# A change to a kernel

A Trainium2 kernel in raw Bass. Each change is traced through the code before it is run; then its result is given, and at the end why.

## The inputs

From the reference program:

~~~python
D_MODEL = 1024
BATCH = 1
SEQ = 256
DEPTH = 2
N_MIXERS = 2
D_FF = 2816
HG_HEADS = 8
HG_KEY = D_MODEL // HG_HEADS
HG_VAL = D_MODEL // HG_HEADS
HG_CHUNK = 64
FOX_HEADS = 16
FOX_HEAD_DIM = D_MODEL // FOX_HEADS
Q_BLOCK = 128
N_HG_LAYERS = (DEPTH + 1) // 2
N_FOX_LAYERS = DEPTH // 2
EPS = 1e-6
MASK_VALUE = -1e30
MIN_GATE = 1e-30
N_A_LAYERS = DEPTH // 2
N_B_LAYERS = DEPTH - N_A_LAYERS
CONV_WIDTH = 3
N_HEADS = 16
N_KV_GROUPS = 4
HEADS_PER_GROUP = N_HEADS // N_KV_GROUPS
HEAD_DIM = D_MODEL // N_HEADS
N_BRANCH = 3
CMP_BLOCK = 32
CMP_STRIDE = 16
CMP_HIDDEN = 2 * HEAD_DIM
SLC_BLOCK = 64
N_SELECT = 16
WINDOW = 512
N_BUCKETS = 32
MAX_EXACT = N_BUCKETS // 2
MAX_DISTANCE = 4096
NEG = -1e30
BIG = 1e30
_drawn_inputs = setup_inputs
def setup_inputs(seed=0):
    out = dict(first_inputs(seed))
    for name, value in second_inputs(seed + 1).items():
        if name != "x":
            out[name + "_2"] = value
    return out
def setup_inputs(seed=0):
    import zlib
    import numpy as np
    out = dict(_drawn_inputs(seed))
    spreads = {}
    factors = {'fox_q_norm_g': 5.418,
     'fox_k_norm_g': 6.003,
     'ffn1_norm_2': 5.656,
     'ffn2_norm_2': 8.0,
     'attn_q_norm_2': 8.0,
     'kv_norm_2': 8.0,
     'k_norm_2': 8.0,
     'cmp_pe_k_2': 8.0,
     'cmp_pe_v_2': 27.456,
     'rel_bias_2': 4.354}
    for name, (base, spread) in spreads.items():
        noise = np.random.default_rng([zlib.crc32(name.encode()), seed]).standard_normal(out[name].shape)
        drawn = base * np.exp(spread * noise) if base else spread * noise
        out[name] = __import__('jax').numpy.asarray(drawn.astype(out[name].dtype))
    for name, factor in factors.items():
        out[name] = (out[name] * factor).astype(out[name].dtype)
    return out
~~~

## The kernel

This version passes the check below. Parts that the changes do not touch are left out, as marked.

~~~python
from contextlib import ExitStack
import numpy as np
import concourse.bass as bass
import concourse.mybir as mybir
from concourse.alu_op_type import AluOpType as ALU
ACT = mybir.ActivationFunctionType
AX = mybir.AxisListType
F32 = mybir.dt.float32
F32R = mybir.dt.float32r
I32 = mybir.dt.int32
P = 128
D = 1024
KT = D // P
T = 256
NT = T // P
# ... lines 16 to 18 left out
CW = 512
# ... lines 20 to 24 left out
DH = 64
GROUPS = 4
CMP_BLOCK, CMP_STRIDE = 32, 16
# ... lines 28 to 34 left out
G_NORM = 0
G_FFN1, G_MIX, G_FFN2 = 48, 64, 80
G_KV = 96
G_CONV = 104
G_LB = 128
G_FOXQ, G_FOXK, G_NSAQ, G_KN = 136, 137, 138, 139
# ... lines 41 to 44 left out
S_HGRN, S_FOX, S_CONV, S_KV, S_NSA = 1, 4, 7, 9, 11
S_FFN = [0, 2, 3, 5, 6, 8, 10, 12]
FFN_GAIN = [G_NORM, G_NORM + 16, G_NORM + 24, G_NORM + 40, G_FFN1, G_FFN2, G_FFN1 + 8, G_FFN2 + 8]
N0 = [sum(CHUNKS[k] for k in STAGES[:s]) for s in range(len(STAGES))]
N_ALL = sum(CHUNKS[k] for k in STAGES)
U = [0, 1, 3, 4, 5, 7, 8, 9, 11, 12, 13, 14, 16]
# ... lines 51 to 66 stand in the diff
hg_zero hg_sig hg_k hg_silu hg_f hg_mm hg_kq hg_pt hg_pa hg_v hg_silu_g hg_gg hg_pv hg_sq hg_rec hg_root hg_out
fx_set fx_gain fx_z fx_ln fx_lf fx_nct fx_nct_turned fx_cc fx_v fx_g fx_sig fx_sc fx_s fx_m fx_exp fx_turned fx_pt fx_pv
fx_scaled fx_gated
# ... lines 70 to 80 left out
    def wait_ge(self, sem, value):
        if value > self.met.get(sem.name, 0):
            self.e.wait_ge(sem, value)
            self.met[sem.name] = value
# ... lines 85 to 95 left out
        self.xt_hi_ = sb("xt_hi_", [P, KT, T], F32R)
        self.xt_lo_ = sb("xt_lo_", [P, KT, T], F32R)
        self.xg = sb("xt_full", [P, 2, CW])
# ... lines 99 to 108 left out
        self.ident = sb("ident", [P, P])
        self.gains = sb("gains", [P, G_ROWS])
        self.rstd_ = sb("rstd_", [P, NT])
        self.diag_ = sb("diag_", [P, NT, P])
# ... lines 113 to 121 left out
        self.bank = [self.ps(f"bank{t}") for t in range(2)]
        self.accs = [self.ps(f"acc{i}") for i in range(4)]
        self.tr = [self.ps(f"tr{i}") for i in range(2)]
# ... lines 125 to 142 left out
    def piece(self, tile, n, half, k=None):
# ... lines 144 to 175 left out
        self.cv_yy = self.area(2048, KT, T)
# ... lines 177 to 252 left out
def sp_program(g, sp):
    def chunk(n):
# ... lines 255 to 257 left out
        for half in range(2):
            sp.wait_ge(g.w_lo, 8 * (n - 1) + 4 * half + 4)
# ... lines 260 to 285 left out
    for t in range(NT):
        for half in range(2):
            cols = slice(half * CW, (half + 1) * CW)
            sp.wait_ge(g.x_new, 4 * X[-1] + 2 * t + half + 1)
# ... lines 290 to 301 stand in the diff
    for f in range(2 if feature_major else 1):
        c = slice((2 * t + f) * P, (2 * t + f + 1) * P)
# ... lines 304 to 311 stand in the diff
                mm(o, wh[:, par, k, c], g.xt_hi_[:, k, :], start=first, stop=False)
                mm(o, wh[:, par, k, c], g.xt_lo_[:, k, :], start=False, stop=False)
                last = mm(o, wl[:, par, k, c], g.xt_hi_[:, k, :], start=False, stop=end)
            else:
                o = out[:, 0:w]
                mm(o, g.xt_hi_[:, k, tok], wh[:, par, k, 0:w], start=first, stop=False)
                mm(o, g.xt_hi_[:, k, tok], wl[:, par, k, 0:w], start=False, stop=False)
                last = mm(o, g.xt_lo_[:, k, tok], wh[:, par, k, 0:w], start=False, stop=end)
    last.then_inc(g.prod, 1)
def act_split(g, act, n, half, k=None):
# ... lines 322 to 324 left out
    act.wait_ge(g.prod, 2 * (n - 2) + 2)
    w = g.source[n][1]
    raw = g.raw[:, half, :, 0:w] if k is None else g.raw[:, half, k, 0:w]
    act.e.activation(g.piece(g.wh, n, half, k), raw, ACT.Copy).then_inc(g.w_hi, 4 if k is None else 1)
def dve_split(g, dve, n, half, k=None):
# ... lines 330 to 334 left out
    dve.e.tensor_tensor(g.piece(g.wl, n, half, k), raw, g.piece(g.wh, n, half, k).bitcast(F32),
                        ALU.subtract).then_inc(g.w_lo, 4 if k is None else 1)
# ... lines 337 to 348 left out
def x_tile(g, t, k):
    return g.x[:, t, k * P:(k + 1) * P]
def pe_wait_x(g, pe, s, t, half):
    before = s - 2 if s > 0 and STAGES[s - 1] == "kv" else s - 1
    if s == 0:
        pe.wait_ge((g.x_in0, g.x_in1)[t], 16)
    elif STAGES[before] == "ffn":
        pe.wait_ge(g.x_new, 4 * X[before] + 2 * t + half + 1)
    else:
        pe.wait_ge(g.x_new, 4 * X[before] + 2 * half + t + 1)
def act_wait_x(g, act, s, t, half):
    before = s - 2 if s > 0 and STAGES[s - 1] == "kv" else s - 1
    if s == 0:
        act.wait_ge((g.x_in0, g.x_in1)[t], 16)
    elif STAGES[before] == "ffn":
# ... lines 364 to 386 stand in the diff
        act_wait_x(g, act, s, t, half)
        act.wait_ge(g.squares, 4 * s + 2 * t + half)
        act.e.activation(g.sq[:], g.x[:, t, half * CW:(half + 1) * CW], ACT.Square,
                         accum_out=g.sums[:, t, half:half + 1]).then_inc(g.squares, 1)
def act_root(g, act, s, t):
    act.wait_ge(g.ms, 2 * s + t + 1)
# ... lines 393 to 460 stand in the diff
            ins.then_inc(g.turned, 1)
def act_turn_o(g, act, u, n):
    for t in range(NT):
        for half in range(2):
# ... lines 465 to 478 stand in the diff
            if c:
                pe.wait_ge(g.x_new, 4 * X[s] + t + 1)
            pe_product(g, pe, n + c, t, g.bank[t], u, both=both)
# ... lines 482 to 484 left out
def dve_out(g, dve, s, n):
    for c in range(2):
        def read(t):
            cols = slice(c * CW, (c + 1) * CW)
            dve.wait_ge(g.prod, 2 * (n + c) + t + 1)
            dve.e.tensor_tensor(g.x[:, t, cols], g.bank[t][:], g.x[:, t, cols], ALU.add).then_inc(g.x_new, 1)
        elementwise_chunk(g, dve, dve_split, n + c, read)
def pe_ffn(g, pe, f, slot=None, chunks=1):
# ... lines 493 to 497 left out
    def turn(c):
        if c == 0 and f == 0:
            pe.wait_ge(g.other_gains, 1)
        for t in range(NT):
            pe.wait_ge(g.h, 22 * f + 2 * c + t + 1)
        pe.wait_ge(g.ht_lo, 12 * f + c)
        for i in range(FC // P):
            for t in range(NT):
                at = i * NT + t
                ins = pe.e.transpose(g.tr[0][:, at * P:(at + 1) * P], g.h_[:, t, i * P:(i + 1) * P], g.ident[:])
        ins.then_inc(g.h_turned, 1)
# ... lines 509 to 566 left out
def act_ffn(g, act, f, slot=None, first=None, loads=None, chunks=1):
# ... lines 568 to 578 left out
    def turn(c):
        act.wait_ge(g.h_turned, 12 * f + c + 1)
        used_out(c)
        act.e.activation(g.hth[:], g.tr[0][:].rearrange("p (i n) -> p i n", n=P), ACT.Copy).then_inc(g.ht_hi, 1)
    for c in range(NCH):
        def read(t):
            act.wait_ge(g.prod, 2 * (n0 + c) + t + 1)
            act.wait_ge(g.rstd, 2 * s + t + 1)
            act.wait_ge(g.h, 22 * f + 2 * (c - 1) + t + 1)
            act.e.activation(g.silu_[:, t, :], g.bank[t][:, 0:FC], ACT.Silu,
                             scale=g.rstd_[:, t:t + 1]).then_inc(g.silu, 1)
        if c:
            act.wait_ge(g.landed_out, 16 * (m_of(f, c - 1) + 1))
            used_out(c - 1)
# ... lines 593 to 599 stand in the diff
        act.wait_ge(g.landed_out, 16 * (m_of(f, c) + 1))
        act.e.activation(g.oh[:, i], g.raw_out[:, i], ACT.Copy).then_inc(g.wo_hi, 1)
        act.wait_ge(g.h_turned, 12 * f + c + i + 1)
        act.e.activation(g.hth[:, i * NT:(i + 1) * NT], g.tr[i][:, 0:T].rearrange("p (i n) -> p i n", n=P),
                         ACT.Copy).then_inc(g.ht_hi, 1)
# ... lines 605 to 611 stand in the diff
                            ALU.subtract).then_inc(g.ht_lo, 1)
    for c in range(NCH):
        def read(t):
            dve.wait_ge(g.silu, 22 * f + 2 * c + t + 1)
            dve.wait_ge(g.h_turned, 12 * f + c)
            dve.wait_ge(g.rstd, 2 * s + t + 1)
            dve.e.scalar_tensor_tensor(g.h_[:, t, :], g.bank[t][:, FC:2 * FC], g.rstd_[:, t:t + 1], g.silu_[:, t, :],
                                       ALU.mult, ALU.mult).then_inc(g.h, 1)
        if c:
            dve.wait_ge(g.wo_hi, 2 * m_of(f, c - 1) + 2)
# ... lines 622 to 628 stand in the diff
        dve.e.tensor_tensor(g.ol[:, i], g.raw_out[:, i], g.oh[:, i].bitcast(F32), ALU.subtract).then_inc(g.wo_lo, 1)
        dve.wait_ge(g.ht_hi, 12 * f + c + i + 1)
        pair = slice(i * NT, (i + 1) * NT)
        dve.e.tensor_tensor(g.htl[:, pair], g.tr[i][:, 0:T].rearrange("p (i n) -> p i n", n=P),
                            g.hth[:, pair].bitcast(F32), ALU.subtract).then_inc(g.ht_lo, 1)
    for t in range(NT):
        for half in range(2):
            cols, a = slice(half * CW, (half + 1) * CW), 2 * t + half
            dve.wait_ge(g.acc, 4 * f + a + 1)
            dve.e.scalar_tensor_tensor(g.x[:, t, cols], g.accs[a][:], 0.5, g.x[:, t, cols], ALU.mult,
                                       ALU.add).then_inc(g.x_new, 1)
def pool_conv(g, pool):
    for i in range(4):
        pool.wait_ge(g.x_new, 4 * X[S_CONV - 1] + i + 1)
    pool.e.memset(g.cv_uu[:, :, 0:2], 0.0).then_inc(g.cv_zero, 1)
def pe_conv(g, pe):
# ... lines 645 to 658 left out
    pe_out(g, pe, S_CONV, U_CONV_Z, n0 + 6, both=True)
def act_conv(g, act):
    n0 = N0[S_CONV]
    act_turn_x(g, act, S_CONV)
    for c in range(6):
        def read(t):
            if c < 2:
                n = 2 * c + t
                act.wait_ge(g.prod, 2 * (n0 + c) + t + 1)
                act.e.activation(g.cv_uu[:, 2 * n:2 * n + 2, 2:], g.bank[t][:].rearrange("p (f n) -> p f n", f=2),
                                 ACT.Copy).then_inc(g.cv_c, 1)
        elementwise_chunk(g, act, act_split, n0 + c, read)
# ... lines 671 to 681 stand in the diff
            n = 2 * (c % 2) + t
            pair, banked = slice(2 * n, 2 * n + 2), g.bank[t][:].rearrange("p (f n) -> p f n", f=2)
            if c in (2, 3):
                dve.wait_ge(g.prod, 2 * (n0 + c) + t + 1)
                dve.wait_ge(g.cv_c, n + 1)
                dve.wait_ge(g.cv_zero, 1)
                dve.e.tensor_tensor(u[:, pair, 2:], banked, u[:, pair, 2:], ALU.mult).then_inc(g.cv_u, 1)
                dve.wait_ge(g.cv_u, n + 1)
                for k in range(2 * n, 2 * n + 2):
                    tap = [g.gains[:, G_CONV + j * KT + k:G_CONV + j * KT + k + 1] for j in range(3)]
                    at = dve.step(dve.e.tensor_scalar(y[:, k], u[:, k, 0:T], tap[0], None, ALU.mult))
                    dve.wait_ge(g.own_dve, at)
                    at = dve.step(dve.e.scalar_tensor_tensor(y[:, k], u[:, k, 1:T + 1], tap[1], y[:, k], ALU.mult, ALU.add))
                    dve.wait_ge(g.own_dve, at)
                    dve.e.scalar_tensor_tensor(y[:, k], u[:, k, 2:T + 2], tap[2], y[:, k], ALU.mult,
                                               ALU.add).then_inc(g.cv_y, 1)
            elif c in (4, 5):
                dve.wait_ge(g.prod, 2 * (n0 + c) + t + 1)
                dve.wait_ge(g.cv_y, 2 * n + 2)
# ... lines 701 to 709 stand in the diff
        pool.wait_ge(g.x_new, 4 * X[S_HGRN - 1] + i + 1)
    pool.e.memset(g.hg_scores[:], 0.0).then_inc(g.hg_zero, 1)
# ... lines 712 to 784 left out
def act_hgrn(g, act):
# ... lines 786 to 788 left out
    def step(i):
# ... lines 790 to 793 left out
        for tile in range(NT if level == 7 else 1):
# ... lines 795 to 798 left out
            if level == 7:
                act.e.activation(pt[0:m, grp, tile].rearrange("p (h n) -> p h n", h=4)[:, :, m:],
                                 acc[0:m, 0:4 * m].rearrange("p (h n) -> p h n", h=4), ACT.Copy).then_inc(g.hg_pa, 1)
            else:
                act.e.activation(pt[:, grp, 2], acc[:], ACT.Copy).then_inc(g.hg_pa, 1)
    def values(grp, t):
# ... lines 805 to 807 left out
        act.e.activation(g.sq[:], g.accs[a][:], ACT.Square).then_inc(g.hg_sq, 1)
# ... lines 809 to 813 left out
    for c in range(8):
        def read(t):
            i = c % 2
            n = 2 * i + t
            act.wait_ge(g.prod, 2 * (n0 + c) + t + 1)
            src = g.bank[t][:].rearrange("p (f n) -> p f n", f=2)
            if c < 2:
                act.e.activation(g.prods[1][:, 2 * n:2 * n + 2], src, ACT.Sigmoid).then_inc(g.hg_sig, 1)
                act.e.activation(g.hg_kk[:, 2 * n:2 * n + 2], src, ACT.Sigmoid, scale=-1.0).then_inc(g.hg_sig, 1)
            elif c < 4:
                act.e.activation(g.hg_qq[:, 2 * n:2 * n + 2], src, ACT.Silu).then_inc(g.hg_silu, 1)
            elif c < 6:
                act.e.activation(g.hg_vv[:, t, i * CW:(i + 1) * CW], g.bank[t][:], ACT.Copy).then_inc(g.hg_v, 1)
# ... lines 827 to 831 left out
    act_turn_o(g, act, U_HGRN_O, n0 + 8)
    act_out(g, act, n0 + 8)
# ... lines 834 to 840 stand in the diff
        hs = slice(4 * grp, 4 * grp + 4)
        m = 2 ** (level - 1) if level else 0
        if level < 8:
            dve.wait_ge(g.hg_mm, hg_mm_at(i, 1))
        if level == 0:
            dve.wait_ge(g.hg_f, 4)
            dve.e.tensor_tensor(qq[:, hs], qq[:, hs], prods[1][:, hs], ALU.mult).then_inc(g.hg_kq, 1)
        elif level < 8:
# ... lines 849 to 862 left out
            dve.e.tensor_tensor(half(qq[:, hs], 1), half(qq[:, hs], 1), other(0), ALU.mult).then_inc(g.hg_kq, 1)
        if level <= 6:
            for tile in range(NT):
# ... lines 866 to 869 left out
                dve.e.copy_predicated(
                    pt[:, grp, tile].rearrange("p (h n) -> p h n", h=4), mask,
                    g.accs[2 * ((i + 1) % 2) + tile][:].rearrange("p (h n) -> p h n", h=4)).then_inc(g.hg_pt, 1)
    sums = g.small[:, 0, 0:2].rearrange("p a n -> p (a n)")[:, 0:16]
    ms, r = g.small[:, 0, 2], g.small[:, 0, 3]
# ... lines 875 to 928 left out
        ins = pe.e.transpose(g.tr[t][:, i * P:(i + 1) * P], src(i), g.ident[:])
    ins.then_inc(g.hr_turned, 1)
def act_turn_heads(g, act, j, dst, gain):
    act.wait_ge(g.hr_turned, j + 1)
    act.e.activation(dst, g.tr[j % 2][:].rearrange("p (i n) -> p i n", i=4), ACT.Copy,
                     scale=g.gains[:, gain:gain + 1]).then_inc(g.hr_done, 1)
# ... lines 935 to 943 left out
def dve_head_squares(g, dve, j, heads):
    t = j % 2
    ss, ms = (g.small[:, t, i, 0:heads] for i in range(2))
# ... lines 947 to 954 left out
        ins = dve.e.tensor_tensor(o, src.rearrange("p (h d) -> p h d", h=heads),
                                  g.small[:, j % 2, 2, 0:heads].unsqueeze(2).to_broadcast([P, heads, DH]), ALU.mult)
# ... lines 957 to 986 left out
def pe_fox(g, pe):
    n0, u = N0[S_FOX], U[S_FOX]
    pe_turn_x(g, pe, S_FOX)
    turn = lambda j: pe_turn_heads(g, pe, J_FOX + j, lambda i: g.fx_tmp[
# ... lines 991 to 1006 left out
        ins = mm(o, lo[:, k], g.xt_hi_[:, k, :], start=False, stop=(k == KT - 1))
# ... lines 1008 to 1072 left out
def act_fox(g, act):
# ... lines 1074 to 1077 left out
    def turn(j):
        c = j // 2
        dst, gain = (g.fx_qt, G_FOXQ) if c < 2 else (g.fx_kt, G_FOXK)
        act_turn_heads(g, act, J_FOX + j, dst[:, 4 * (c % 2):4 * (c % 2) + 4, (j % 2) * P:(j % 2 + 1) * P], gain)
# ... lines 1082 to 1092 left out
    act.wait_ge(g.own_act, act.step(act.e.activation(e, e, ACT.Exp, scale=-1.0)))
# ... lines 1094 to 1101 left out
    def turn_p(i):
# ... lines 1103 to 1106 left out
        act.e.activation(g.fx_ptb[:, i % 2, 0:n], g.tr[0][:, 0:n], ACT.Copy).then_inc(g.fx_pt, 1)
    slot = fx_slots(scores, turn_p, lambda i: None, lambda: None)
    for c in range(4, 8):
        def read(t):
            i = c % 2
            act.wait_ge(g.prod, 2 * (n0 + c) + t + 1)
            if c < 6:
                act.e.activation(g.fx_vv[:, t, i * CW:(i + 1) * CW], g.bank[0][:], ACT.Copy).then_inc(g.fx_v, 1)
                return
            cols = g.fx_gate[:, t, i * CW:(i + 1) * CW]
            if i == 0:
                act.e.activation(cols, g.bank[0][:], ACT.Copy).then_inc(g.fx_g, 1)
                return
            if t == 0:
                act.wait_ge(g.fx_g, 2)
                for tile in range(NT):
                    first = g.fx_gate[:, tile, 0:CW]
                    act.e.activation(first, first, ACT.Sigmoid).then_inc(g.fx_sig, 1)
            act.e.activation(cols, g.bank[0][:], ACT.Sigmoid).then_inc(g.fx_g, 1)
        if c == 5:
            act.wait_ge(g.fx_nct_turned, 1)
            act.e.activation(g.fx_ccb, g.tr[0][:, 0:NT * FOX_HEADS].rearrange("p (t h) -> p t h", t=NT), ACT.Copy,
                             scale=-1.0).then_inc(g.fx_cc, 1)
        elementwise_chunk(g, act, act_split, n0 + c, read, (lambda j: slot((c - 5) * 2 * KT + j)) if c >= 5 else None,
                          by_tile=c >= 5)
    act_turn_o(g, act, U_FOX_O, n0 + 8)
    act_out(g, act, n0 + 8)
# ... lines 1134 to 1140 stand in the diff
    for c in range(4):
        def read(t):
            j = 2 * c + t
# ... lines 1144 to 1154 left out
    dve.e.scalar_tensor_tensor(z, z, 0.0, e, ALU.min, ALU.subtract).then_inc(g.fx_lf, 1)
# ... lines 1156 to 1167 left out
    def normalise():
# ... lines 1169 to 1171 left out
        for t in range(NT):
            for half in range(2):
                r = g.fx_den[:, t, 8 * half:8 * half + 8].unsqueeze(2).to_broadcast([P, 8, DH])
                dve.e.tensor_tensor(tmp[:, t, half * CW:(half + 1) * CW].rearrange("p (h d) -> p h d", h=8),
                                    g.accs[2 * t + half][:].rearrange("p (h d) -> p h d", h=8), r,
                                    ALU.mult).then_inc(g.fx_scaled, 1)
    slot = fx_slots(scores, lambda i: None, lambda i: None, normalise)
    for c in range(4, 8):
        def read(t):
            if c < 7:
                return
            for half in range(2):
# ... lines 1184 to 1189 left out
                dve.e.tensor_tensor(tmp[:, t, cols], tmp[:, t, cols], g.fx_gate[:, t, cols],
                                    ALU.mult).then_inc(g.fx_gated, 1)
        if c == 5:
            dve.wait_ge(g.fx_lf, 1)
            dve.wait_ge(g.own_dve, dve.step(dve.e.tensor_scalar(z, z, -1.0, None, ALU.mult)))
            dve.wait_ge(g.fx_set, 2)
            dve.e.tensor_tensor_scan(g.fx_nc[0:H], g.fx_ones[0:H], z, 0.0, ALU.mult, ALU.add).then_inc(g.fx_nct, 1)
# ... lines 1197 to 1200 left out
def act_kv_loads(g, act):
    t = g.t
    for i in range(4):
        act.wait_ge(g.x_new, 4 * X[S_FFN[5] - 1] + i + 1)
# ... lines 1205 to 1210 left out
def pool_kv(g, pool):
    for i in range(4):
        pool.wait_ge(g.x_new, 4 * X[S_FFN[5] - 1] + i + 1)
# ... lines 1214 to 1218 left out
def pool_cmp_bias(g, pool):
    pool.wait_ge(g.tb_in, 16 * (P // COPIES))
    pool.wait_ge(g.kv_set, 2)
    for t in range(NT):
        first = T - P * t + CMP_BLOCK - 1 - P
        n = (T - 1 - first) // CMP_STRIDE + 1
        pool.e.tensor_copy(g.cb[:, t, :, 0:n], g.tb[:, :, first:first + CMP_STRIDE * (n - 1) + 1:CMP_STRIDE]
                           ).then_inc(g.kv_cb, 1)
def pe_bias_slot(g, pe, j):
# ... lines 1228 to 1233 stand in the diff
def act_bias_slot(g, act, j):
    if j == 8:
        act.wait_ge(g.kv_rows_mm, 1)
        act.e.activation(g.rows[0:NSA_HEADS], g.accs[0][0:NSA_HEADS, :], ACT.Copy).then_inc(g.kv_rows, 1)
        act.wait_ge(g.kv_rows, 1)
        act.e.dma_start(g.bias_rows.rearrange("c h w -> h c w"),
                        g.rows[0:NSA_HEADS].unsqueeze(1).to_broadcast([NSA_HEADS, COPIES, REL_W])).then_inc(g.bias_wrote, 16)
# ... lines 1241 to 1269 left out
        ins = pe.e.matmul(o, g.w1[rows, i], b[rows, :, b0:b0 + n, i % 16], start=(i == 0), stop=(i == CMP_BLOCK - 1))
    if i == CMP_BLOCK - 1:
        ins.then_inc(g.kv_hidden, 1)
def act_kv(g, act):
    n0 = N0[S_KV]
    act_turn_x(g, act, S_KV)
    for c in range(3):
        def read(t):
            j = 2 * (c - 1) + t
            if c == 0:
                act.wait_ge(g.prod, 2 * n0 + t + 1)
                act.wait_ge(g.bias_wrote, 16)
                act.e.activation(g.kv0[:, 2 * t:2 * t + 2], g.bank[t][:].rearrange("p (f n) -> p f n", f=2),
                                 ACT.Copy).then_inc(g.kv_kv0, 1)
# ... lines 1284 to 1286 left out
            act.wait_ge(g.prod, 2 * (n0 + c) + t + 1)
            act.e.activation(g.vv[:, c - 1, t, :, 0:DH], g.bank[t][:, GROUPS * DH:CW].rearrange("p (g d) -> p g d", g=GROUPS),
                             ACT.Copy).then_inc(g.kv_vv, 1)
            act_head_rms(g, act, J_KV + j, g.bank[t][:, 0:GROUPS * DH], GROUPS)
# ... lines 1291 to 1297 stand in the diff
            if c == 0:
                return
            if j >= 2:
# ... lines 1301 to 1303 left out
        if c == 0:
            dve.wait_ge(g.kv_kv0, 2)
            for i in range(2):
                col = g.gains[:, G_PE + 16 * i:G_PE + 16 * i + 16].unsqueeze(1).to_broadcast([P, GROUPS * T // 16, 16])
                dve.e.tensor_tensor(g.blk[i].rearrange("p g (n j) -> p (g n) j", j=16),
                                    g.kv0.rearrange("p g (n j) -> p (g n) j", j=16), col, ALU.add).then_inc(g.kv_blk, 1)
# ... lines 1310 to 1316 stand in the diff
    elif j == 21:
        pe.wait_ge(g.kv_gelu, 2)
        for kv in range(2):
            for gr in range(GROUPS):
                i = kv * GROUPS + gr
                ins = pe.e.matmul(g.accs[0][0:n, i * DH:(i + 1) * DH], g.hid[:, kv, gr * n:(gr + 1) * n], g.w2[:, kv],
                                  start=True, stop=True)
        ins.then_inc(g.kv_out_mm, 1)
    elif j == 25:
        pe.wait_ge(g.kv_vc, 1)
        pe.wait_ge(g.kv_rows8, 1)
        pe.e.matmul(g.accs[1][:, 0:GROUPS * DH], g.rows8.rearrange("p h n -> p (h n)"),
# ... lines 1329 to 1369 left out
def dve_compress_slot(g, dve, j):
    n = NC_CMP
    if j == 21:
        ss, ms, r = (g.small[0:n, 0, i, 0:GROUPS] for i in range(3))
# ... lines 1374 to 1377 left out
        dve.wait_ge(g.own_dve, dve.step(dve.e.tensor_scalar(ms, ss, 1.0 / DH, EPS, ALU.mult, ALU.add)))
        dve.e.reciprocal(ss, ms).then_inc(g.kv_rec, 1)
# ... lines 1380 to 1383 left out
    elif j == 25:
# ... lines 1385 to 1387 left out
        for half in range(2):
            v4 = o.rearrange("p (g d) -> p g d", g=GROUPS)[:, 2 * half:2 * half + 2].unsqueeze(2).to_broadcast(
                [P, 2, 4, DH])
            dve.e.tensor_tensor(g.vcb[:, half].rearrange("p (g h d) -> p g h d", g=2, h=4), v4, mask,
                                ALU.mult).then_inc(g.kv_vcb, 1)
    elif j == 29:
        dve.wait_ge(g.kv_kct, 3)
        dve.e.scalar_tensor_tensor(
            g.kct2[0:DH, :, 1, 0:n], g.tr[1][0:DH, 0:GROUPS * NB_CMP].rearrange("p (g n) -> p g n", g=GROUPS)[:, :, 0:n],
            g.gains[0:DH, G_KN:G_KN + 1], g.kct2[0:DH, :, 0, 0:n].bitcast(F32), ALU.mult, ALU.subtract).then_inc(g.kv_kct, 1)
# ... lines 1398 to 1403 left out
def ns_part(time, part, stack, scores, turn, values):
    for do, lag in ((values, 4), (turn, 3)) if part == 0 else ((scores, 1), (stack, 0)):
# ... lines 1406 to 1411 left out
    return (g.hth, g.htl)[h // 2 % 2][:].rearrange("p (i a) n -> p i (a n)", i=2)[:, h % 2]
def ns_keys(split):
# ... lines 1414 to 1420 stand in the diff
    return mm(out[:], g.xt_lo_[:, k, tok], g.wh[:, n % 2, k, :], start=False, stop=k == KT - 1)
def pe_nsa(g, pe):
    H, n0, u = NSA_HEADS, N0[S_NSA], U[S_NSA]
    tmp = g.ns_tmp
    score, turned, pv = (g.accs[0], g.accs[1]), (g.tr[0], g.accs[2]), g.accs[3]
    pe_turn_x(g, pe, S_NSA)
# ... lines 1427 to 1435 left out
        ins = mm(o, lo[:, k], g.xt_hi_[:, k, :], start=False, stop=(k == KT - 1))
# ... lines 1437 to 1472 left out
    def turn(h):
        for t in range(NT):
            pe.wait_ge(g.ns_exp, 2 * h + t + 1)
            pe.wait_ge(g.ns_pt, 2 * (h - 1) + t + 1)
            if h == 0:
                pe.wait_ge(g.ns_gates, 1)
            if h >= 8:
                pe.wait_ge(g.ns_cpt, 1)
            n = (t + 1) * P
            for br in range(2):
                for b in range(t + 1):
                    ins = pe.e.transpose(turned[t][:, br * n + b * P:br * n + (b + 1) * P],
                                         g.ns_p[h % 2][t][:, br, b * P:(b + 1) * P], g.ident[:])
            ins.then_inc(g.ns_turned, 1)
# ... lines 1487 to 1505 left out
    def c_values(half, banks):
        pe.wait_ge(g.kv_vcb, 2)
        pe.wait_ge(g.ns_cpt, half + 1)
        for t in range(NT):
            pe.e.matmul(banks[t][:], g.cpt[:, t], g.vcb[:, half], start=True, stop=True).then_inc(g.ns_cpv, 1)
    def turn_o(half, banks):
        for t in range(NT):
            pe.wait_ge(g.ns_co, 2 * half + t + 1)
            for k in range(4):
                at = half * CW + k * P
                ins = pe.e.transpose(banks[t][:, k * P:(k + 1) * P], tmp[:, t, at:at + P], g.ident[:])
            ins.then_inc(g.turned, 1)
    out = [(c, t) for c in range(2) for t in range(NT)]
    out_bank = [g.bank[0], g.bank[1], g.accs[0], g.accs[1]]
# ... lines 1520 to 1526 stand in the diff
            pe.wait_ge(g.ns_co, 4)
        ins = pe_out_k(g, pe, n0 + 2 + c, t, k, out_bank[i], U_NSA_O)
        if k == KT - 1:
            ins.then_inc(g.prod, 1)
    def part(time, half):
# ... lines 1532 to 1535 left out
        if (time, half) == (20, 0):
            c_values(1, (g.tr[1], g.accs[1]))
# ... lines 1538 to 1550 left out
        for half in range(2):
# ... lines 1552 to 1561 left out
def act_nsa(g, act):
# ... lines 1563 to 1569 left out
    def root(t0, t1):
# ... lines 1571 to 1582 left out
    act.e.activation(g.gt, g.accs[0][0:3 * NSA_HEADS, 0:T], ACT.Sigmoid).then_inc(g.ns_gt, 1)
    def stack(h):
# ... lines 1585 to 1588 left out
        for odd in range(2):
            high = slice(DH * odd, DH * odd + DH)
            act.e.activation(ns_queries(g, h + odd)[0:DH], g.tr[1][high, 0:T], ACT.Copy,
                             scale=g.gains[0:DH, G_NSAQ:G_NSAQ + 1]).then_inc(g.ns_qh, 1)
# ... lines 1593 to 1599 left out
    def turn(h):
        for t in range(NT):
            act.wait_ge(g.ns_turned, 2 * h + t + 1)
            act.wait_ge(g.ns_pv, h)
            act.e.activation(g.ns_pt_[t].rearrange("p b n -> p (b n)"), (g.tr[0], g.accs[2])[t][:, 0:2 * (t + 1) * P],
                             ACT.Copy).then_inc(g.ns_pt, 1)
# ... lines 1606 to 1608 left out
    def c_turn(half):
        act.wait_ge(g.ns_cturned, half + 1)
        act.wait_ge(g.ns_cpv, 2 * half)
        act.e.activation(g.cpt.rearrange("p t n -> p (t n)"), g.tr[0][:, 0:T], ACT.Copy).then_inc(g.ns_cpt, 1)
    def turn_o(half, banks):
        for t in range(NT):
# ... lines 1615 to 1621 stand in the diff
            act.e.activation(g.gates.rearrange("p t h b -> p (t h b)"), g.tr[0][:, 0:NT * 3 * NSA_HEADS],
                             ACT.Copy).then_inc(g.ns_gates, 1)
        ns_part(time, half, lambda h: None, lambda h: None, turn, lambda h: None)
        ns_part(time, half, stack, lambda h: None, lambda h: None, lambda h: None)
        ns_part(time, half, lambda h: None, scores, lambda h: None, lambda h: None)
        if (time, half) == (8, 1):
            root(2, 4)
        if (time, half) in ((9, 0), (18, 0)):
            c_exp(time // 18)
        if (time, half) in ((10, 1), (19, 1)):
# ... lines 1632 to 1636 left out
        for half in range(2):
# ... lines 1638 to 1642 left out
    for half in range(2):
        act_split(g, act, n0 + 4, half)
# ... lines 1645 to 1651 stand in the diff
    def heads(j, bank):
        i, t = j // 2, j % 2
# ... lines 1654 to 1658 left out
    dve.e.tensor_tensor(ns_keys(g.ol)[0:DH], g.kt[0:DH], ns_keys(g.oh)[0:DH].bitcast(F32),
                        ALU.subtract).then_inc(g.ns_klo, 1)
# ... lines 1661 to 1663 left out
    def stack(h):
        if h % 2:
            return
        for odd in range(2):
            q = ns_queries(g, h + odd)
            dve.wait_ge(g.ns_qh, h + odd + 1)
            dve.e.scalar_tensor_tensor(q[DH:P], g.tr[1][DH * odd:DH * odd + DH, 0:T], g.gains[0:DH, G_NSAQ:G_NSAQ + 1],
                                       q[0:DH].bitcast(F32), ALU.mult, ALU.subtract).then_inc(g.ns_ql, 1)
# ... lines 1672 to 1685 left out
    def values(h):
# ... lines 1687 to 1691 left out
        dve.wait_ge(g.own_dve, dve.step(dve.e.tensor_tensor(coef, coef, gates[:, :, h, 1:3], ALU.mult)))
        dve.wait_ge(g.ns_o, h - 1)
        dve.e.tensor_tensor(g.ob[:, h % 2], pv[:, :, :, 0:DH],
                            coef.unsqueeze(3).to_broadcast([P, NT, 2, DH]), ALU.mult).then_inc(g.ns_ob, 1)
    def c_softmax(half):
# ... lines 1697 to 1699 left out
        dve.e.tensor_tensor(g.ns_c, g.ns_c, mx.unsqueeze(3).to_broadcast([P, NT, 8, NB_CMP]),
                            ALU.subtract).then_inc(g.ns_csub, 1)
    def c_gates(half):
# ... lines 1703 to 1706 left out
        for t in range(NT):
            at = dve.step(dve.e.scalar_tensor_tensor(sm[:, t], sm[:, t], g.rowmask[:, t:t + 1], gates[:, t, hs, 0],
                                                     ALU.mult, ALU.mult))
        dve.wait_ge(g.own_dve, at)
        dve.e.tensor_tensor(g.ns_c, g.ns_c, sm.unsqueeze(3).to_broadcast([P, NT, 8, NB_CMP]),
                            ALU.mult).then_inc(g.ns_cp, 1)
    def c_values(half, banks):
        dve.wait_ge(g.ns_o, 8 * half + 8)
        for t in range(NT):
            cols = tmp[:, t, half * CW:(half + 1) * CW]
            dve.wait_ge(g.ns_cpv, 2 * half + t + 1)
# ... lines 1718 to 1727 stand in the diff
                heads(2 + t, g.bank[t])
        if (time, half) in ((9, 0), (18, 0)):
            c_softmax(time // 18)
        if (time, half) in ((9, 1), (18, 1)):
# ... lines 1732 to 1740 left out
        for half in range(2):
# ... lines 1742 to 1747 left out
    def add(i, bank):
        c, t = i // 2, i % 2
        cols = slice(c * CW, (c + 1) * CW)
        dve.wait_ge(g.prod, 2 * (n0 + 2) + i + 1)
        dve.e.tensor_tensor(g.x[:, t, cols], bank[:], g.x[:, t, cols], ALU.add).then_inc(g.x_new, 1)
# ... lines 1753 to 1778 left out
    for half in range(2):
# ... lines 1780 to 1952 left out
~~~

## The check

Each version is built for the chip and then run in the instruction-level simulator with its race detector on. The run must end, and the outputs must be finite and agree with the reference within bounds. A version can fail by a data race, a semaphore race, a deadlock, NaN or inf, wrong values, a read of memory that it has not written, or a refusal by the build. The simulator fills memory that was never written with NaN and refuses most reads of bytes that still belong to an earlier tile.

## Change 1, to the kernel above

~~~diff
--- before.py
+++ after.py
@@ -51,16 +51,31 @@
 U_HGRN_O, U_FOX_O, U_CONV_Z, U_NSA_O = 2, 6, 10, 15
 X = [0, 1, 2, 3, 4, 5, 6, 7, 8, None, 9, 10, 11]
 DIAG = {S_HGRN: 0, S_FOX: 1, S_CONV: 2, S_KV: 3, S_NSA: 4}
+GAIN = {**dict(zip(S_FFN, FFN_GAIN)), S_HGRN: G_NORM + 8, S_FOX: G_NORM + 32, S_CONV: G_MIX, S_KV: G_KV,
+        S_NSA: G_MIX + 8}
+BY_K = (S_HGRN, S_CONV, S_KV)
 M_FOX, M_NSA = 3 * NCH, 7 * NCH + 1
 def m_of(f, c):
     return f * NCH + c + (f >= 3) + (f >= 7)
+def turn_order(s):
+    if s in BY_K:
+        return [(t, k) for k in range(KT) for t in range(NT)]
+    return [(t, k) for t in range(NT) for k in range(KT)]
+def pieces_for(u, t, k, feature_major, both):
+    if both:
+        return 8 * (k // 4) + 8
+    if u not in U:
+        return 8 * t + 4 * (k // 4) + 4
+    if U.index(u) in BY_K:
+        return 2 * k + (2 if feature_major else t + 1)
+    return 8 * (1 if feature_major else t) + k + 1
 def turned_before(u):
     return u - (u > U_CONV_Z)
 J_FOX, J_KV, J_NSA = 0, 8, 12
 SEMAPHORES = """
 first_in x_in0 x_in1 consts_in arena_in rel_in bias_wrote tb_in stored landed0 landed1 landed_out
 w_hi w_lo prod wo_hi wo_lo second acc narrow_mm
-turned scaled xt_hi xt_lo squares ms root rstd diag x_new
+turned xt_hi xt_lo squares ms root rstd diag x_new
 first_gains other_turned other_gains lb_e lower_bound
 silu h h_turned ht_hi ht_lo
 hr_sq hr_rec hr_root hr_normed hr_turned hr_done
@@ -290,12 +305,9 @@
             sp.e.dma_start(o[:, t, cols], g.x[:, t, cols]).then_inc(g.stored, 16)
     sp.wait_ge(g.stored, 64)
 def pe_product(g, pe, n, t, out, u, w=CW, feature_major=False, slot=None, both=False):
-    def operands(half):
-        pe.wait_ge(g.w_lo, 8 * n + 4 * half + 4)
-        if both:
-            pe.wait_ge(g.xt_lo, 4 * u + 2 * half + 2)
-        else:
-            pe.wait_ge(g.xt_lo, 4 * u + 2 * (1 if feature_major else t) + half + 1)
+    def operands(k):
+        pe.wait_ge(g.w_lo, 8 * n + 4 * (k // 4) + 4)
+        pe.wait_ge(g.xt_lo, 16 * u + pieces_for(u, t, k, feature_major, both))
     wh, wl, par = g.wh, g.wl, n % 2
     tok = slice(t * P, (t + 1) * P)
     mm = pe.e.matmul
@@ -304,8 +316,8 @@
         for k in range(KT):
             if slot and k:
                 slot(t * KT + k)
-            if f == 0 and k % 4 == 0:
-                operands(k // 4)
+            if f == 0:
+                operands(k)
             first, end = k == 0, k == KT - 1
             if feature_major:
                 o = out[:, f * T:(f + 1) * T]
@@ -364,23 +376,22 @@
         act.wait_ge(g.x_new, 4 * X[before] + 2 * t + half + 1)
     else:
         act.wait_ge(g.x_new, 4 * X[before] + 2 * half + t + 1)
+def x_turned(g, t, k):
+    bank = (g.tr[0], g.tr[1], g.accs[0], g.accs[1])[2 * t + k // 4]
+    return bank[:, k % 4 * P:(k % 4 + 1) * P]
 def pe_turn_x(g, pe, s):
-    u = U[s]
     for t in range(NT):
         for half in range(2):
-            if t:
-                pe.wait_ge(g.scaled, 4 * s + half + 1)
             pe_wait_x(g, pe, s, t, half)
             if s in DIAG:
                 pe.wait_ge(g.diag, 2 * DIAG[s] + t + 1)
             elif s == 0:
                 pe.wait_ge(g.first_gains, 2)
-            for k in range(4):
-                o = g.tr[half][:, k * P:(k + 1) * P]
+            for k in range(4 * half, 4 * half + 4):
                 if s in DIAG:
-                    ins = pe.e.matmul(o, x_tile(g, t, 4 * half + k), g.diag_[:, t, :], start=True, stop=True)
+                    ins = pe.e.matmul(x_turned(g, t, k), x_tile(g, t, k), g.diag_[:, t, :], start=True, stop=True)
                 else:
-                    ins = pe.e.transpose(o, x_tile(g, t, 4 * half + k), g.ident[:])
+                    ins = pe.e.transpose(x_turned(g, t, k), x_tile(g, t, k), g.ident[:])
             ins.then_inc(g.turned, 1)
 def act_squares(g, act, s, t):
     for half in range(2):
@@ -393,68 +404,54 @@
     act.wait_ge(g.squares, 4 * s + 2 * t + 2)
     act.e.activation(g.sums[:, t, 3:4], g.sums[:, t, 1:2], ACT.Sqrt, scale=1.0 / D,
                      bias=g.sums[:, t, 2:3]).then_inc(g.root, 1)
+def act_norm(g, act, s):
+    for t in range(NT):
+        act_squares(g, act, s, t)
+    for t in range(NT):
+        act_root(g, act, s, t)
 def act_turn_x(g, act, s, first=None):
     u, free = U[s], 2 * N0[s]
-    deferred = s not in DIAG
     act.step(act.e.activation(g.sums[:, 0, 4:5], g.ident[:, 0:1], ACT.Sqrt))
-    if not deferred:
-        act_squares(g, act, s, 0)
-        act_root(g, act, s, 0)
-    for t in range(NT):
-        if deferred:
+    if s in DIAG:
+        for t in range(NT):
             act_squares(g, act, s, t)
-        elif t == 0:
-            act_squares(g, act, s, 1)
-            act_root(g, act, s, 1)
-        for half in range(2):
-            act.wait_ge(g.scaled, 4 * s + 2 * t + half + 1)
-            act.wait_ge(g.prod, free)
-            act.e.activation(g.xt_hi_[:, 4 * half:4 * half + 4, t * P:(t + 1) * P],
-                             g.xg[:, half, :].rearrange("p (k n) -> p k n", k=4), ACT.Copy).then_inc(g.xt_hi, 1)
-        if first and t == 0:
+            act_root(g, act, s, t)
+    act.wait_ge(g.prod, free)
+    for t, k in turn_order(s):
+        act.wait_ge(g.turned, 4 * turned_before(u) + 2 * t + k // 4 + 1)
+        act.e.activation(g.xt_hi_[:, k, t * P:(t + 1) * P], x_turned(g, t, k), ACT.Copy,
+                         scale=g.gains[:, GAIN[s] + k:GAIN[s] + k + 1]).then_inc(g.xt_hi, 1)
+        if first and (t, k) == (0, KT - 1):
             first()
-    if deferred:
-        for t in range(NT):
-            act_root(g, act, s, t)
 def dve_ms(g, dve, s, t):
     dve.wait_ge(g.squares, 4 * s + 2 * t + 2)
     dve.e.tensor_scalar(g.sums[:, t, 2:3], g.sums[:, t, 0:1], 1.0 / D, EPS, ALU.mult, ALU.add).then_inc(g.ms, 1)
     dve.wait_ge(g.root, 2 * s + t + 1)
     dve.e.reciprocal(g.rstd_[:, t:t + 1], g.sums[:, t, 3:4]).then_inc(g.rstd, 1)
-def dve_turn_x(g, dve, s, gain, first=None):
+def dve_norm(g, dve, s):
+    for t in range(NT):
+        dve_ms(g, dve, s, t)
+def dve_turn_x(g, dve, s, first=None):
     u = U[s]
-    def norm(t):
-        dve_ms(g, dve, s, t)
-        dve.wait_ge(g.rstd, 2 * s + t + 1)
-        dve.e.tensor_scalar(g.diag_[:, t, :], g.ident[:], g.rstd_[:, t:t + 1], None, ALU.mult).then_inc(g.diag, 1)
     if s in DIAG:
-        norm(0)
-    for t in range(NT):
-        for half in range(2):
-            dve.wait_ge(g.turned, 4 * turned_before(u) + 2 * t + half + 1)
-            if t:
-                dve.wait_ge(g.xt_lo, 4 * u + half + 1)
-            by = g.gains[:, gain + 4 * half:gain + 4 * half + 4].unsqueeze(2).to_broadcast([P, 4, P])
-            dve.e.tensor_tensor(g.xg[:, half, :].rearrange("p (k n) -> p k n", k=4),
-                                g.tr[half][:].rearrange("p (k n) -> p k n", k=4), by, ALU.mult).then_inc(g.scaled, 1)
-        if s in DIAG and t == 0:
-            norm(1)
-        for half in range(2):
-            dve.wait_ge(g.xt_hi, 4 * u + 2 * t + half + 1)
-            dve.wait_ge(g.scaled, 4 * s + 2 * t + half + 1)
-            place = slice(4 * half, 4 * half + 4), slice(t * P, (t + 1) * P)
-            dve.e.tensor_tensor(g.xt_lo_[:, place[0], place[1]], g.xg[:, half, :].rearrange("p (k n) -> p k n", k=4),
-                                g.xt_hi_[:, place[0], place[1]].bitcast(F32), ALU.subtract).then_inc(g.xt_lo, 1)
-        if first and t == 0:
+        for t in range(NT):
+            dve_ms(g, dve, s, t)
+            dve.wait_ge(g.rstd, 2 * s + t + 1)
+            dve.e.tensor_scalar(g.diag_[:, t, :], g.ident[:], g.rstd_[:, t:t + 1], None, ALU.mult).then_inc(g.diag, 1)
+    for i, (t, k) in enumerate(turn_order(s)):
+        dve.wait_ge(g.turned, 4 * turned_before(u) + 2 * t + k // 4 + 1)
+        dve.wait_ge(g.xt_hi, 16 * u + i + 1)
+        place = g.xt_hi_[:, k, t * P:(t + 1) * P].bitcast(F32)
+        dve.e.scalar_tensor_tensor(g.xt_lo_[:, k, t * P:(t + 1) * P], x_turned(g, t, k),
+                                   g.gains[:, GAIN[s] + k:GAIN[s] + k + 1], place, ALU.mult,
+                                   ALU.subtract).then_inc(g.xt_lo, 1)
+        if first and (t, k) == (0, KT - 1):
             first()
-    if s not in DIAG:
-        for t in range(NT):
-            dve_ms(g, dve, s, t)
 def pe_turn_o(g, pe, u, src, ready):
     for t in range(NT):
         for half in range(2):
             if t:
-                pe.wait_ge(g.xt_lo, 4 * u + half + 1)
+                pe.wait_ge(g.xt_lo, 16 * u + 4 * half + 4)
             pe.wait_ge(*ready(t))
             for k in range(4):
                 ins = pe.e.transpose(g.tr[half][:, k * P:(k + 1) * P], src(t, 4 * half + k), g.ident[:])
@@ -465,14 +462,14 @@
             act.wait_ge(g.turned, 4 * turned_before(u) + 2 * t + half + 1)
             act.wait_ge(g.prod, 2 * n)
             act.e.activation(g.xt_hi_[:, 4 * half:4 * half + 4, t * P:(t + 1) * P],
-                             g.tr[half][:].rearrange("p (k n) -> p k n", k=4), ACT.Copy).then_inc(g.xt_hi, 1)
+                             g.tr[half][:].rearrange("p (k n) -> p k n", k=4), ACT.Copy).then_inc(g.xt_hi, 4)
 def dve_turn_o(g, dve, u):
     for t in range(NT):
         for half in range(2):
-            dve.wait_ge(g.xt_hi, 4 * u + 2 * t + half + 1)
+            dve.wait_ge(g.xt_hi, 16 * u + 8 * t + 4 * half + 4)
             place = slice(4 * half, 4 * half + 4), slice(t * P, (t + 1) * P)
             dve.e.tensor_tensor(g.xt_lo_[:, place[0], place[1]], g.tr[half][:].rearrange("p (k n) -> p k n", k=4),
-                                g.xt_hi_[:, place[0], place[1]].bitcast(F32), ALU.subtract).then_inc(g.xt_lo, 1)
+                                g.xt_hi_[:, place[0], place[1]].bitcast(F32), ALU.subtract).then_inc(g.xt_lo, 4)
 def pe_out(g, pe, s, u, n, both=False):
     for c in range(2):
         for t in range(NT):
@@ -593,7 +590,7 @@
             act.e.activation(g.oh[:], g.raw_out[:], ACT.Copy).then_inc(g.wo_hi, 2)
         slot_c = (lambda j: slot(2 * KT * c + j)) if slot and c < chunks else None
         elementwise_chunk(g, act, act_split, n0 + c, read, slot_c, by_tile=bool(slot_c),
-                          between=(lambda: turn(c - 1)) if c else None)
+                          between=(lambda: turn(c - 1)) if c else (lambda: act_norm(g, act, s)))
     c = NCH - 1
     for i in range(FC // P):
         act.wait_ge(g.second, 20 * f + 18 + i + 1)
@@ -605,7 +602,7 @@
 def dve_ffn(g, dve, f, slot=None, first=None, chunks=1):
     s = S_FFN[f]
     n0 = N0[s]
-    dve_turn_x(g, dve, s, FFN_GAIN[f], first)
+    dve_turn_x(g, dve, s, first)
     def turn(c):
         dve.wait_ge(g.ht_hi, 12 * f + c + 1)
         dve.e.tensor_tensor(g.htl[:], g.tr[0][:].rearrange("p (i n) -> p i n", n=P), g.hth[:].bitcast(F32),
@@ -622,7 +619,7 @@
             dve.e.tensor_tensor(g.ol[:], g.raw_out[:], g.oh[:].bitcast(F32), ALU.subtract).then_inc(g.wo_lo, 2)
         slot_c = (lambda j: slot(2 * KT * c + j)) if slot and c < chunks else None
         elementwise_chunk(g, dve, dve_split, n0 + c, read, slot_c, by_tile=bool(slot_c),
-                          between=(lambda: turn(c - 1)) if c else None)
+                          between=(lambda: turn(c - 1)) if c else (lambda: dve_norm(g, dve, s)))
     c = NCH - 1
     for i in range(FC // P):
         dve.wait_ge(g.wo_hi, 2 * m_of(f, c) + i + 1)
@@ -671,11 +668,11 @@
     for n in range(4):
         act.wait_ge(g.cv_z, n + 1)
         act.wait_ge(g.prod, 2 * (n0 + 6))
-        act.e.activation(g.xt_hi_[:, 2 * n:2 * n + 2], g.cv_yy[:, 2 * n:2 * n + 2], ACT.Copy).then_inc(g.xt_hi, 1)
+        act.e.activation(g.xt_hi_[:, 2 * n:2 * n + 2], g.cv_yy[:, 2 * n:2 * n + 2], ACT.Copy).then_inc(g.xt_hi, 4)
     act_out(g, act, n0 + 6)
 def dve_conv(g, dve):
     n0 = N0[S_CONV]
-    dve_turn_x(g, dve, S_CONV, G_MIX)
+    dve_turn_x(g, dve, S_CONV)
     y, u = g.cv_yy, g.cv_uu
     for c in range(6):
         def read(t):
@@ -701,9 +698,9 @@
                 dve.e.tensor_tensor(y[:, pair], y[:, pair], banked, ALU.mult).then_inc(g.cv_z, 1)
         elementwise_chunk(g, dve, dve_split, n0 + c, read)
     for n in range(4):
-        dve.wait_ge(g.xt_hi, 4 * U_CONV_Z + n + 1)
+        dve.wait_ge(g.xt_hi, 16 * U_CONV_Z + 4 * n + 4)
         dve.e.tensor_tensor(g.xt_lo_[:, 2 * n:2 * n + 2], y[:, 2 * n:2 * n + 2],
-                            g.xt_hi_[:, 2 * n:2 * n + 2].bitcast(F32), ALU.subtract).then_inc(g.xt_lo, 1)
+                            g.xt_hi_[:, 2 * n:2 * n + 2].bitcast(F32), ALU.subtract).then_inc(g.xt_lo, 4)
     dve_out(g, dve, S_CONV, n0 + 6)
 def pool_hgrn(g, pool):
     for i in range(4):
@@ -834,7 +831,7 @@
 def dve_hgrn(g, dve):
     n0 = N0[S_HGRN]
     kk, qq, pt, prods = g.hg_kk, g.hg_qq, g.hg_scores, g.prods
-    dve_turn_x(g, dve, S_HGRN, G_NORM + 8)
+    dve_turn_x(g, dve, S_HGRN)
     made = {}
     def step(i):
         level, grp = HG_STEPS[i]
@@ -1134,7 +1131,7 @@
 def dve_fox(g, dve):
     n0 = N0[S_FOX]
     H, tmp = FOX_HEADS, g.fx_tmp
-    dve_turn_x(g, dve, S_FOX, G_NORM + 32)
+    dve_turn_x(g, dve, S_FOX)
     dve_narrow(g, dve, M_FOX, H, g.oh, g.ol)
     gq = g.gains[:, G_FOXQ:G_FOXQ + 1]
     dve.e.tensor_scalar(gq, gq, DH ** -0.5, None, ALU.mult).then_inc(g.fx_gain, 1)
@@ -1228,6 +1225,7 @@
     rb = g.relb[0:REL_ROWS]
     if j == 8:
         pe.wait_ge(g.rel_in, 32)
+        pe.wait_ge(g.xt_lo, 16 * U[S_FFN[5]] + 16)
         pe.wait_ge(g.kv_set, 1)
         pe.e.matmul(g.accs[0][0:NSA_HEADS, :], rb, g.onehot[0:REL_ROWS], start=True,
                     stop=True).then_inc(g.kv_rows_mm, 1)
@@ -1291,7 +1289,7 @@
         elementwise_chunk(g, act, act_split, n0 + c, read)
 def dve_kv(g, dve):
     n0 = N0[S_KV]
-    dve_turn_x(g, dve, S_KV, G_KV)
+    dve_turn_x(g, dve, S_KV)
     for c in range(3):
         def read(t):
             j = 2 * (c - 1) + t
@@ -1310,7 +1308,7 @@
 def pe_compress_slot(g, pe, j):
     n = NC_CMP
     if j == 4:
-        pe.wait_ge(g.scaled, 4 * S_FFN[6] + 4)
+        pe.wait_ge(g.xt_lo, 16 * U[S_FFN[6]] + KT)
         pe_kv_turn(g, pe, 3)
     elif 8 <= j < 16:
         pe_hidden(g, pe, 16 + j)
@@ -1414,7 +1412,7 @@
     return split[:].rearrange("p a b -> p (a b)").rearrange("p (b g n) -> p b g n", b=2, g=GROUPS)
 def pe_out_k(g, pe, n, t, k, out, u):
     pe.wait_ge(g.w_lo, 8 * n + 4 * (k // 4) + 4)
-    pe.wait_ge(g.xt_lo, 4 * u + 2 * (k // 4) + t + 1)
+    pe.wait_ge(g.xt_lo, 16 * u + 8 * (k // 4) + 4 * t + 4)
     tok, mm = slice(t * P, (t + 1) * P), pe.e.matmul
     mm(out[:], g.xt_hi_[:, k, tok], g.wh[:, n % 2, k, :], start=k == 0, stop=False)
     mm(out[:], g.xt_hi_[:, k, tok], g.wl[:, n % 2, k, :], start=False, stop=False)
@@ -1520,7 +1518,7 @@
     def out_k(i, k):
         c, t = out[i]
         if k == 0 and i < 2:
-            pe.wait_ge(g.xt_lo, 4 * U_NSA_O + 2)
+            pe.wait_ge(g.xt_lo, 16 * U_NSA_O + 8)
         elif k == 0 and i == 2:
             pe.wait_ge(g.ns_csc, H)
         elif k == 0:
@@ -1615,7 +1613,7 @@
             act.wait_ge(g.turned, 4 * turned_before(U_NSA_O) + 2 * half + t + 1)
             act.wait_ge(g.prod, 2 * (n0 + 1) + 2)
             act.e.activation(g.xt_hi_[:, 4 * half:4 * half + 4, t * P:(t + 1) * P],
-                             banks[t][:].rearrange("p (k n) -> p k n", k=4), ACT.Copy).then_inc(g.xt_hi, 1)
+                             banks[t][:].rearrange("p (k n) -> p k n", k=4), ACT.Copy).then_inc(g.xt_hi, 4)
     def part(time, half):
         if (time, half) == (0, 0):
             act.wait_ge(g.ns_gt_turned, 1)
@@ -1645,7 +1643,7 @@
 def dve_nsa(g, dve):
     n0 = N0[S_NSA]
     tmp, gates = g.ns_tmp, g.gates
-    dve_turn_x(g, dve, S_NSA, G_MIX + 8)
+    dve_turn_x(g, dve, S_NSA)
     gq = g.gains[:, G_NSAQ:G_NSAQ + 1]
     dve.e.tensor_scalar(gq, gq, DH ** -0.5, None, ALU.mult).then_inc(g.ns_gain, 1)
     dve_narrow(g, dve, M_NSA, 3 * NSA_HEADS, g.hth, g.htl)
@@ -1718,10 +1716,10 @@
             dve.e.tensor_tensor(cols, banks[t][:], cols, ALU.add).then_inc(g.ns_co, 1)
     def turn_o(half, banks):
         for t in range(NT):
-            dve.wait_ge(g.xt_hi, 4 * U_NSA_O + 2 * half + t + 1)
+            dve.wait_ge(g.xt_hi, 16 * U_NSA_O + 8 * half + 4 * t + 4)
             place = slice(4 * half, 4 * half + 4), slice(t * P, (t + 1) * P)
             dve.e.tensor_tensor(g.xt_lo_[:, place[0], place[1]], banks[t][:].rearrange("p (k n) -> p k n", k=4),
-                                g.xt_hi_[:, place[0], place[1]].bitcast(F32), ALU.subtract).then_inc(g.xt_lo, 1)
+                                g.xt_hi_[:, place[0], place[1]].bitcast(F32), ALU.subtract).then_inc(g.xt_lo, 4)
     def part(time, half):
         if (time, half) == (9, 0):
             for t in range(NT):
~~~

### Trace

1. Hunks in order.
   - Tables `GAIN`, `BY_K`, `turn_order`, `pieces_for` are added. Semaphore `scaled` is removed.
   - `pe_product` waits per k on `xt_lo`, now 16 counts per u.
   - `x_turned` spreads the turned x over tr[0], tr[1], accs[0], accs[1]. `pe_turn_x` loses its `scaled` wait.
   - `act_norm` and `dve_norm` are added. `act_turn_x` and `dve_turn_x` work on 128-column pieces from PSUM; `xg` is not used there.
   - `pe_turn_o`, `act_turn_o`, `dve_turn_o`, the conv tail and the NSA `turn_o` count by 4.
   - The FFN `between` of chunk 0 carries the norm. `dve_turn_x` calls lose an argument.
   - `pe_bias_slot` gains an `xt_lo` wait. `pe_compress_slot` j == 4 changes its wait. `pe_out_k` and `out_k` are rescaled.

2. Counts of `xt_hi` and `xt_lo`. Each x turn emits 16 pieces at +1, and each o turn emits four at +4, so every u spans 16. U is [0,1,3,4,5,7,8,9,11,12,13,14,16] and the o turns are 2, 6, 10, 15. No u from 0 to 16 is missing, so the base `16 * u` holds. DVE waits `16 * u + i + 1`; ACT emits in the same `turn_order`. These counts agree.

3. `pieces_for` by hand.
   - Token-major, s = 0, t = 0, k = 0: 1. t = 1, k = 7: 16, the last piece.
   - BY_K, piece index 2k + t: k = 3, t = 1 asks 8, and index 7 completes 8. Feature-major k = 3 asks 8, both tiles.
   - Non-BY_K feature-major asks 8 + k + 1, and tile 0 is done by 8.
   - f = 1 has no wait, but f = 0 has already waited for k = 7 on the in-order PE.
   - HGRN_O and FOX_O: `8 * t + 4 * (k // 4) + 4` matches the loops t then half.
   - CONV_Z with `both`: k < 4 needs n = 0 and 1, which is 8; otherwise 16.
   - NSA_O: half, then t: `8 * (k // 4) + 4 * t + 4`. `out_k`'s 8 is both tiles of half 0.
   All of them land on the producing piece.

4. Is the reuse of tr banks without `scaled` safe? Old tile 1 overwrote tile 0's bank; now each (t, half) has its own bank. Within one x turn nothing is overwritten. Later writers of tr and accs on PE come after products that have waited for all 16 `xt_lo`, except the slots, taken in step 6.

5. Are accs[0] and accs[1] free at t = 1?
   - After an FFN, `x_new` counts reads of accs[a] in order a. t = 1, half = 0 waits for count 3 and half = 1 for 4, while accs[0] and accs[1] were read at 1 and 2.
   - After NSA, out_bank[2] is accs[0] and out_bank[3] is accs[1]. Tile 0, half 1 waits `2 * 1 + 0 + 1` = 3, which is the read of accs[0]. PE then writes it at t = 1, half 0, whose own wait is only 2, but 3 is already met. Half 1 waits 4, the read of accs[1].
   - After HGRN, FOX and conv, the x_new waits sit behind the output product, which depends on the earlier consumption of accs.
   - FFN[6] at s = 10 waits for X[8], not for KV. KV's own x turn was consumed before its product. The compression hidden sum is open from i = 0 to 31 across this turn, and its bank `o` is in left-out lines. Whether that is accs[0] or accs[1] cannot be read here; it stays a risk.

6. Slots. Bias j == 8 writes accs[0], which holds tile 1 pieces k < 4; `16 * U[S_FFN[5]] + 16` closes that. Neither ACT nor DVE needs this slot to finish its pieces, since the turns precede the chunks, so no cycle arises. Compress j == 4 precedes `pe_kv_turn(3)`; `16 * U[S_FFN[6]] + KT` means tile 0 is fully read, which empties tr[0] and tr[1] because s = 10 is tile-major. Writes at j == 21 and 25 are in chunk 1, after PE waited for 16.

7. Gains reads on ACT in the x turn are new. At s = 0 PE waits for `first_gains` 2 before the turn, and ACT waits for `turned`, so the order is transitive. Other gains are waited for by PE at `c == 0 and f == 0`, before any later turn. `GAIN` equals the arguments removed: +8, +32, G_MIX, G_KV, G_MIX + 8, and FFN_GAIN. The bank that the other gains' transpose uses is left out.

8. Operand rules. ACT reads PSUM with a [P, 1] scale and writes F32R, as the head turn already reads with such a scale. The DVE instruction has one PSUM tensor input, one SBUF tensor input and one SBUF pointer scalar, all starting at partition 0. At most one tensor comes from PSUM, as the Trainium skill's PSUM page requires.

9. Norm deferral. `act_norm` does squares for both tiles, then roots; `dve_ms` waits for squares 2t + 2, gives ms, waits for root, gives rstd. ACT root 0 needs ms 1, which needs only squares. No cycle. Reads of chunk 0 wait for `rstd`, so `between` has to run before the first read on DVE. The body of `elementwise_chunk` is left out, so this place is not settled. In DIAG stages both norms run before the pieces, and PE's diag wait needs nothing later. ACT's wait for `prod` at `free` needs only earlier stages.

10. WAR on xt_hi_: one `prod` wait at `free` covers all pieces, since it precedes them on ACT. DVE's xt_lo_ writes follow xt_hi. x is stable during the late squares, because DVE adds into it only after `acc`.

11. Do ACT and DVE meet in a bank? ACT reads piece k + 1 of tr[0] while DVE reads piece k of the same bank, on all four quadrants. Nothing orders the two. The Trainium skill's PSUM page says two engines in one bank and quadrant collide even as reads. No bytes are written by either, so it is no read/write race; columns are disjoint. Whether the simulator's detector counts a pair of reads is not shown. This is the largest printed concern.

12. Weighing. All rescaled counts match their producers, bank reuse is closed by x_new and xt_lo waits, and the operands are legal. Open are the read-read overlap, the left-out banks of the other gains' transpose and the hidden sum, and the place of `between`. The riskiest new access is PE's tile 1 turn into accs[0] and accs[1], closed after NSA by the 3 and 4 of `pe_wait_x` and in the bias slot by the added wait. The forecast leans to a pass, with a bank conflict as the leading alternative.

Verdict before the run: it passes the check (chance of passing: 66 in 100).

### Result

The version failed with a data race.

~~~text
PsumBankConflict: PSUM bank conflict (core 0): DVE READ(tr0) and the earlier Activation READ(tr0) both use PSUM bank 6, partitions 0-31, and nothing orders them: the earlier instruction is Activation instruction #11 and engine DVE is only synchronized with Activation instructions through #8.
Prior Instruction I-1013 : ACT Activation out=[dt.float32r@xt_hi__set+768:[[2048, 128], [1, 128]]] in=[dt.float32@tr0_set+384:[[512, 128], [1, 128]], 0, dt.float32@gains_set+3:[[174, 128], [1, 1]], 0] func=ActivationFunctionType.Copy  update:S[xt_hi]++1
Current Instruction I-3762 : DVE TensorScalarPtr wait:S[xt_hi]>=1 out=[dt.float32r@xt_lo__set:[[2048, 128], [1, 128]]] in=[dt.float32@tr0_set:[[512, 128], [1, 128]], dt.float32@gains_set:[[174, 128], [1, 1]], dt.float32@xt_hi__set:[[2048, 128], [1, 128]]] op0=AluOpType.mult reverse0=False op1=AluOpType.subtract reverse1=False apply_transpose=False is_tensor_scalar_addr=False is_scalar_tensor_tensor=True is_tensor_tensor_scan=False negate_second_output=False  update:S[xt_lo]++1
~~~

## Trying a fix

Step 11 found it: DVE I-3762 reads tr0 after only xt_hi>=1, while ACT I-1013 reads column 384 of bank 6. A repair must make DVE wait for ACT's last piece of each bank, in both orders of turn_order.

~~~diff
--- before.py
+++ after.py
@@ -439,7 +439,8 @@
             dve.wait_ge(g.rstd, 2 * s + t + 1)
             dve.e.tensor_scalar(g.diag_[:, t, :], g.ident[:], g.rstd_[:, t:t + 1], None, ALU.mult).then_inc(g.diag, 1)
-    for i, (t, k) in enumerate(turn_order(s)):
+    for t, k in turn_order(s):
         dve.wait_ge(g.turned, 4 * turned_before(u) + 2 * t + k // 4 + 1)
-        dve.wait_ge(g.xt_hi, 16 * u + i + 1)
+        last = 8 * (k // 4) + 7 + t if s in BY_K else 8 * t + 4 * (k // 4) + 4
+        dve.wait_ge(g.xt_hi, 16 * u + last)
         place = g.xt_hi_[:, k, t * P:(t + 1) * P].bitcast(F32)
         dve.e.scalar_tensor_tensor(g.xt_lo_[:, k, t * P:(t + 1) * P], x_turned(g, t, k),
~~~

Tile by tile, ACT ends the four banks at counts 4, 8, 12 and 16; under BY_K it ends them at 7, 8, 15 and 16. DVE now enters each bank after its end. ACT never waits there for xt_lo, and `first` follows count 8 on ACT, so no cycle is added. The left-out banks of the other gains and the hidden sum, and the place of `between`, may still hold a second fault. Chance of passing: 72 in 100.

The patched version passed the check.

The passing run confirms that waiting for ACT's end in each bank removes the conflict; it was not run on a chip. The patch cures the fault and keeps the turn from PSUM, but gives up the overlap of ACT and DVE within a bank. "A repair must make DVE wait for ACT's last piece of each bank" is too strong: holding ACT's next read of a bank for DVE's `xt_lo` would also order the pair.

## Why change 1 failed

The rule comes from the Trainium skill's PSUM page: two engines must not use one bank and quadrant at once, reads included. Before the change only DVE read the turned bank in this step, because ACT read the SBUF copy `g.xg`.

The kernel would also go wrong on a chip when the reads overlap: that page measured such pairs raising `PSUM_COLLISION`, with mostly wrong data.

The trace in hindsight. Step 11 reached the exact pair, then set it aside with "Whether the simulator's detector counts a pair of reads is not shown". The check's list names data races and semaphore races but does not mention bank conflicts, so that doubt was literally true. But the page includes reads against reads and disjoint columns, and a race detector was on, so the unordered pair supported forecasting a failure. "No bytes are written by either" answers a different rule.

Step 12 then ranked an unordered pair, present from the first pieces of stage 0, below a pass. It named the accs writes as the riskiest access, although step 5 had closed most of them.

The counts in steps 2, 3 and 5 stand on recount. The doubts about the hidden sum's bank and the place of `between` were not confirmed: the patched version passed and changes neither `between` nor the use of accs[0] and accs[1] at FFN[6].

To carry over. When a change makes two engines access the same PSUM bank, check for each bank and 32-partition quadrant they share that a wait separates one engine's accesses from the other's. Disjoint columns and read-only access do not excuse the overlap.
